# A change to a kernel

A Trainium2 kernel in Tile. Each change is traced through the code before it is run; then its result is given, and at the end why.

## The inputs

From the reference program:

~~~python
D_MODEL = 2048
BATCH = 1
SEQ = 512
DEPTH = 1
GRID_W = 64
CTX_LEN = 256
FOURIER_GROUPS = 4
FOURIER_GROUP_W = 128
FOURIER_W = FOURIER_GROUPS * FOURIER_GROUP_W
MLA_HEADS = 8
Q_RANK = 512
KV_RANK = 256
QK_NOPE = 128
QK_ROPE = 64
QK_HEAD = QK_NOPE + QK_ROPE
V_HEAD = 128
ROPE_THETA = 10000.0
AXIS_PAIRS = QK_ROPE // 4
Q_BLOCK = 128
CONV_W = 512
CONV_K = 3
N_BRANCH = 3
D_FF = ((8 * D_MODEL // 3 + 255) // 256) * 256
N_MOD = 6
RMS_EPS = 1e-6
OFF_F = 0
OFF_CQ = OFF_F + FOURIER_W
OFF_CKV = OFF_CQ + Q_RANK
OFF_KR = OFF_CKV + KV_RANK
OFF_CX = OFF_KR + QK_ROPE
OFF_CB = OFF_CX + CONV_W
OFF_CC = OFF_CB + CONV_W
OFF_G = OFF_CC + CONV_W
N_IN = OFF_G + N_BRANCH * D_MODEL
kernel_name = "hybrid_fourier_mla_shortconv_dit"
_first_inputs = setup_inputs
_narrow_inputs = setup_inputs
~~~

The reference program's inputs, by name, type and shape:

~~~text
x: float32 [1, 512, 2048]
c: float32 [1, 2048]
ctx: float32 [1, 256, 2048]
c_ctx: float32 [2048]
w_ada: float32 [1, 2048, 12288]
b_ada: float32 [1, 12288]
norm_mix: float32 [1, 2048]
norm_ffn: float32 [1, 2048]
w_in: float32 [1, 2048, 9024]
b_gate: float32 [1, 6144]
q_a_norm: float32 [1, 512]
kv_a_norm: float32 [1, 256]
w_uq: float32 [1, 512, 1536]
w_ukv: float32 [1, 256, 2048]
q_norm: float32 [1, 192]
k_norm: float32 [1, 192]
w_f_out: float32 [1, 512, 2048]
w_mla_out: float32 [1, 1024, 2048]
conv_w: float32 [1, 3, 512]
w_conv_out: float32 [1, 512, 2048]
w_out: float32 [1, 2048, 2048]
w_ffn_gate: float32 [1, 2048, 5632]
w_ffn_up: float32 [1, 2048, 5632]
w_ffn_down: float32 [1, 5632, 2048]
~~~

## The kernel

This version passes the check below. Parts that the changes do not touch are left out, as marked.

~~~python
import math
from contextlib import ExitStack
import concourse.bass as bass
import concourse.tile as tile
from concourse import mybir
from concourse.masks import make_identity
from concourse._compat import with_exitstack
F32 = mybir.dt.float32
F32R = mybir.dt.float32r
BF16 = mybir.dt.bfloat16
AF = mybir.ActivationFunctionType
ALU = mybir.AluOpType
AX = mybir.AxisListType
PS = bass.MemoryType.PSUM
DR = bass.MemoryType.DRAM
P = 128
T = 512
D = 2048
KT = D // P
NCTX = 256
DFF = 5632
H = 8
NOPE = 128
ROPE = 64
KEYS = T + NCTX
OFF_CQ, OFF_CKV, OFF_CX, OFF_CB, OFF_CC, OFF_G = 512, 1024, 1344, 1856, 2368, 2880
EPS = 1e-6
@with_exitstack
def hybrid_block(ctx: ExitStack, tc: tile.TileContext, I, out):
    nc = tc.nc
    mul, add, sub = ALU.mult, ALU.add, ALU.subtract
    w_ada, w_in = I["w_ada"][0], I["w_in"][0]
    w_uq, w_ukv = I["w_uq"][0], I["w_ukv"][0]
    const = ctx.enter_context(tc.tile_pool(name="const", bufs=1))
    tmp = ctx.enter_context(tc.tile_pool(name="tmp", bufs=3))
    small = ctx.enter_context(tc.tile_pool(name="small", bufs=2))
    ypool = ctx.enter_context(tc.tile_pool(name="ypool", bufs=8))
    dram = ctx.enter_context(tc.tile_pool(name="dram", bufs=1, space=DR))
    padr = ctx.enter_context(tc.tile_pool(name="padr", bufs=1, side="right"))
    for pool, n in ((const, 56), (padr, 56)):
        pad = pool.tile([P, n], F32, name="pad")
        nc.gpsimd.memset(pad, 0.0)
    def t2(name="t2"):
        return tmp.tile([P, 512], F32, tag="t2", name=name)
    def yt(name, dt):
        return ypool.tile([P, 2, 512], dt, tag="yt", name=name)
    def tk(t):
        return slice(t * P, (t + 1) * P)
    def split_load(src, a, n):
        raw = stage.tile([P, a, n], F32, tag="raw", name="raw")
        nc.sync.dma_start(raw, src)
        hi = stage.tile([P, a, n], F32R, tag="whi", name="whi")
        lo = stage.tile([P, a, n], F32R, tag="wlo", name="wlo")
        nc.scalar.copy(hi, raw)
        nc.vector.tensor_tensor(lo, raw, hi.bitcast(F32), op=sub)
        return hi, lo
    def wblk(w, k0, nk, c0, n):
        return split_load(w[k0 * P:(k0 + nk) * P, c0:c0 + n].rearrange("(k p) n -> p k n", p=P), nk, n)
    def mm3(ps, a, b, start, stop):
        nc.tensor.matmul(ps, a[0], b[0], start=start, stop=False)
        nc.tensor.matmul(ps, a[1], b[0], start=False, stop=False)
        nc.tensor.matmul(ps, a[0], b[1], start=False, stop=stop)
    def split_to(hi, lo, src):
        nc.scalar.copy(hi, src)
        nc.vector.tensor_tensor(lo, src, hi.bitcast(F32), op=sub)
    ident = const.tile([P, P], F32, name="ident")
    make_identity(nc, ident)
    ones = const.tile([P, P], F32, name="ones")
    nc.vector.memset(ones, 1.0)
    mhalf = const.tile([P, 8], F32, name="mhalf")
    nc.vector.memset(mhalf, -0.5)
    cols = const.tile([P, P], F32, name="cols")
    cols2 = const.tile([P, P], F32, name="cols2")
    C_C, C_CC, C_NM, C_NF, C_BG, C_QA, C_KVA, C_QN, C_KN = 0, 16, 32, 48, 64, 112, 116, 118, 119
    C2_BA, C2_CW = 0, 96
    def rsq(dst, v):
        nc.gpsimd.tensor_tensor(dst, v, mhalf[:, :v.shape[-1]], op=ALU.pow)
    silc = const.tile([P, 32], F32, name="silc")
    modc = const.tile([P, 4, 16], F32, name="modc")
    a2 = const.tile([P, 16], F32, name="a2")
    AL = const.tile([P, KT, 2], F32, name="AL")
    SH = const.tile([P, KT, 2], F32, name="SH")
    gqk = const.tile([P, 1], F32, name="gqk")
    st_q = const.tile([P, 4], F32, name="st_q")
    rcq = const.tile([P, 4], F32, name="rcq")
    rcq2 = const.tile([P, 4], F32, name="rcq2")
    st_kv = const.tile([P, 6], F32, name="st_kv")
    rkv = const.tile([P, 6], F32, name="rkv")
    rkv2 = const.tile([P, 6], F32, name="rkv2")
    krss = const.tile([P, 6], F32, name="krss")
    krot = const.tile([P, 6, ROPE], F32, name="krot")
    spx = [dram.tile([P, 2, 512], F32, name=f"spx{i}") for i in range(8)]
    spa = [dram.tile([P, 512], F32, name=f"spa{i}") for i in range(KT)]
    spg = [dram.tile([P, 512], F32, name=f"spg{i}") for i in range(KT)]
    spn = [[dram.tile([P, 2, 512], F32, name=f"spn{c}_{i}") for i in range(8)] for c in range(3)]
    spf = [dram.tile([P, 3, 256], F32, name=f"spf{i}") for i in range(DFF // 256)]
    spt = [dram.tile([P, 2, 4, 256], F32, name=f"spt{i}") for i in range(DFF // 256)]
    actx = ExitStack()
    actp = actx.enter_context(tc.tile_pool(name="act1", bufs=16, reuse_waits="tile"))
    stage = actx.enter_context(tc.tile_pool(name="stage1", bufs=3, reuse_waits="tile"))
    sx = ExitStack()
    spool = sx.enter_context(tc.tile_pool(name="spool", bufs=6, reuse_waits="tile"))
    rx = ExitStack()
    rawpool = rx.enter_context(tc.tile_pool(name="rawpool", bufs=5, side="right", reuse_waits="tile"))
    psx = ExitStack()
    psp = psx.enter_context(tc.tile_pool(name="ps0", bufs=5, space=PS, reuse_waits="tile"))
    def bank(tag, name, bufs):
        return psp.tile([P, 512], F32, tag=tag, name=name, bufs=bufs)
    def act(name, dt):
        return actp.tile([P, 2, 512], dt, tag="act", name=name)
    order = ExitStack()
    order.enter_context(tc.manual_schedule(engines={mybir.EngineType.SP}))
    xs = small.tile([P, 4, 2], F32, name="xs", bufs=1)
    xT = [yt(f"xT{i}", F32) for i in range(8)]
    def load_tok(src, nt, half, ss, poolf):
        r = []
        for t in range(nt):
            x = poolf()
            nc.sync.dma_start(x, src[t * P:(t + 1) * P, half * 1024:(half + 1) * 1024])
            r.append(x)
        tok_stats(r, half, ss)
        return r
    def tok_stats(r, half, ss):
        for t, x in enumerate(r):
            junk = tmp.tile([P, 1024], BF16, tag="junk", name="junk", bufs=1)
            nc.scalar.activation(junk, x, AF.Square, accum_out=ss[:, t, half:half + 1])
    xr_ = [load_tok(I["x"][0], 4, 0, xs, lambda: spool.tile([P, 1024], F32, tag="s", name="xtok")),
           load_tok(I["x"][0], 4, 1, xs, lambda: actp.tile([P, 1024], F32, tag="act", name="xtok"))]
    rows = t2("rows")
    rows2 = t2("rows2")
    def load_rows(dst, r0, ap, n):
        (nc.scalar if dst is rows else nc.gpsimd).dma_start(dst[r0:r0 + n, :P], ap)
# ... lines 133 to 143 left out
    def x_tr(half):
        r = xr_[half]
        for k in range(8):
            kt = half * 8 + k
            pt = bank("tp", "ptx", 2)
            for t in range(4):
                nc.tensor.transpose(pt[:, t * P:(t + 1) * P], r[t][:, k * P:(k + 1) * P], ident)
            if half == 0 or k % 2 == 0:
                nc.vector.tensor_copy(xT[kt // 2][:, kt % 2], pt)
            else:
                nc.scalar.copy(xT[kt // 2][:, kt % 2], pt)
# ... lines 155 to 163 left out
    cst = [actp.tile([P, 8, P], F32R, tag="act", name=f"cst{i}") for i in range(2)]
# ... lines 165 to 171 left out
    def bcast_rows(dst, rs, n):
        pt = bank("tp", "ptb", 2)
        for t in range(n):
            dg = small.tile([P, P], F32, tag="dg", name="dg", bufs=2)
            nc.vector.tensor_scalar(dg, ident, rs[:, t:t + 1], None, op0=mul)
            nc.tensor.matmul(pt[:, t * P:(t + 1) * P], ones, dg, start=True, stop=True)
        nc.vector.tensor_copy(dst, pt[:, :n * P])
    def row_rstd(ss, n, width):
        ms = small.tile([P, 8], F32, tag="ms", name="ms")
        nc.vector.tensor_tensor(ms[:, :n], ss[:, :, 0], ss[:, :, 1], op=add)
        nc.vector.tensor_scalar(ms[:, :n], ms[:, :n], 1.0 / width, EPS, op0=mul, op1=add)
        rs = small.tile([P, 8], F32, tag="rs", name="rs")
        rsq(rs[:, :n], ms[:, :n])
        return rs
    rbc = spool.tile([P, 512], F32, tag="rbc", name="rbc", bufs=1)
# ... lines 187 to 191 left out
    rbc_c = spool.tile([P, NCTX], F32, tag="rbcc", name="rbc_c", bufs=1)
    POOL_UNITS = (0, 2, 4)
    fps = [bank("ps", f"fps{t}", 5) for t in range(4)]
    fq = []
    def f_step(n=1):
        for _ in range(n):
            if fq:
                c, j, t, fw = fq.pop(0)
                mm3(fps[t], (hh[c][:, j, tk(t)], hl[c][:, j, tk(t)]), fw,
                    c == 0 and j == 0, c == 7 and j == 1)
    for c in range(8):
        gv = bank("gv", "gv", 1) if c % 2 else bank("ps", "gv", 5)
        late = []
        for k2 in range(8):
            if k2 % 2:
                raw = stage.tile([P, 2, 2, 256], F32, tag="raw", name="raws")
            else:
                raw = rawpool.tile([P, 2, 2, 256], F32, tag="raws", name="raws", bufs=4)
            for s in range(2):
                nc.sync.dma_start(raw[:, :, s], w_ada[k2 * 256:(k2 + 1) * 256, s * D + c * 256:s * D + (c + 1) * 256]
                                  .rearrange("(k p) n -> p k n", p=P))
            rf = raw.rearrange("p k s n -> p k (s n)")
            hi = stage.tile([P, 2, 512], F32R, tag="whi", name="whi")
            lo = stage.tile([P, 2, 512], F32R, tag="wlo", name="wlo")
            nc.scalar.copy(hi, rf)
            eng = nc.gpsimd if k2 in POOL_UNITS else nc.vector
            eng.tensor_tensor(lo, rf, hi.bitcast(F32), op=sub)
            for j in range(2):
                kt = 2 * k2 + j
                nc.tensor.matmul(gv, cst[kt // 8][:, kt % 8], hi[:, j], start=kt == 0, stop=False)
            late.append((k2, lo))
            f_step()
            if len(late) > 1 or k2 == 7:
                for u, lo in late:
                    for j in range(2):
                        kt = 2 * u + j
                        nc.tensor.matmul(gv, cst[kt // 8][:, kt % 8], lo[:, j], start=False, stop=kt == KT - 1)
                late = []
        g4 = t2("g4")
# ... lines 231 to 234 left out
        gs = small.tile([P, 4, 2, 2], F32, tag="gs", name="gs")
        nc.vector.tensor_copy(gs.rearrange("p a b c -> p (a b c)"), pt[:, :16])
        g2 = small.tile([P, 4, 2], F32, tag="g2", name="g2")
# ... lines 238 to 253 left out
        rawf = stage.tile([P, 2, 512], F32, tag="raw", name="rawf")
        nc.sync.dma_start(rawf, w_in[2 * c * P:2 * (c + 1) * P, 0:512].rearrange("(k p) n -> p k n", p=P))
        for j in range(2):
            fhi = rawpool.tile([P, 512], F32R, tag="fhi", name="fhi", bufs=3)
            flo = rawpool.tile([P, 512], F32R, tag="flo", name="flo", bufs=3)
            split_to(fhi, flo, rawf[:, j])
            fq += [(c, j, t, (fhi, flo)) for t in range(4)]
    f_step(8)
    Fh = [spool.tile([P, 2, 512], F32R, tag="s", name=f"Fh{i}") for i in range(2)]
    Fl = [spool.tile([P, 2, 512], F32R, tag="s", name=f"Fl{i}") for i in range(2)]
    for t in range(4):
        split_to(Fh[t // 2][:, t % 2], Fl[t // 2][:, t % 2], fps[t])
    def hk(kt, sl=slice(None)):
        return hh[kt // 2][:, kt % 2, sl], hl[kt // 2][:, kt % 2, sl]
    mod_steps = []
    mod_acc = [None]
    def mod_step(b, kt):
        raw = stage.tile([P, 1024], F32, tag="raw", name="raw")
        nc.sync.dma_start(raw, w_ada[kt * P:(kt + 1) * P, 2 * D + b * 1024:2 * D + (b + 1) * 1024])
        if kt == 0:
            mod_acc[0] = apool.tile([P, 1024], F32, tag="macc", name="macc", bufs=1)
            nc.vector.tensor_scalar(mod_acc[0], raw, silc[:, 0:1], None, op0=mul)
        else:
            nc.vector.scalar_tensor_tensor(mod_acc[0], raw, silc[:, kt:kt + 1], mod_acc[0], op0=mul, op1=add)
        if kt == KT - 1:
            acc = mod_acc[0]
            pt = bank("tp", "ptm", 2)
            hi = stage.tile([P, 2, 512], F32R, tag="whi", name="mhi")
            lo = stage.tile([P, 2, 512], F32R, tag="wlo", name="mlo")
            split_to(hi, lo, acc.rearrange("p (a n) -> p a n", a=2))
            for i in range(2):
                nc.tensor.matmul(pt, sel[:, i], hi[:, i], start=i == 0, stop=False)
                nc.tensor.matmul(pt, sel[:, i], lo[:, i], start=False, stop=i == 1)
            r2 = t2("r2")
            nc.vector.tensor_copy(r2[:2], pt[:2])
# ... lines 289 to 298 left out
    def mods(n=1):
        for _ in range(n):
            if mod_steps:
                mod_step(*mod_steps.pop(0))
    rx.close()
    cqx = ExitStack()
    cqp = cqx.enter_context(tc.tile_pool(name="cqp", bufs=4, side="right", reuse_waits="tile"))
    cqr = [spool.tile([P, 2, 512], F32, tag="s", name=f"cqr{i}") for i in range(2)]
    ctok = [[None, None], [None, None]]
    cqps = [bank("ps", f"cqp{t}", 5) for t in range(4)]
    for k2 in range(8):
        w = wblk(w_in, 2 * k2, 2, OFF_CQ, 512)
        nc.sync.dma_start(spx[k2], xT[k2])
        if 2 <= k2 < 6:
            i, t = (k2 - 2) // 2, k2 % 2
            ctok[i][t] = ypool.tile([P, 1024], F32, tag="yt", name="ctok")
            nc.sync.dma_start(ctok[i][t], I["ctx"][0][tk(t), i * 1024:(i + 1) * 1024])
        for j in range(2):
            kt = 2 * k2 + j
            for t in range(4):
                mm3(cqps[t], hk(kt, tk(t)), (w[0][:, j], w[1][:, j]), kt == 0, kt == KT - 1)
    for t in range(4):
        junk = tmp.tile([P, 1024], BF16, tag="junk", name="junk", bufs=1)
# ... lines 322 to 326 left out
    cqT = [[cqp.tile([P, 512], F32R, tag="cq3", name=f"cqT{j}{s}", bufs=8) for s in range(2)] for j in range(4)]
# ... lines 328 to 335 left out
    cs = small.tile([P, 2, 2], F32, name="cs", bufs=1)
# ... lines 337 to 339 left out
    for q in range(4):
        hch[q] = ypool.tile([P, 4, NCTX], F32R, tag="yt", name=f"hch{q}")
        hcl[q] = ypool.tile([P, 4, NCTX], F32R, tag="yt", name=f"hcl{q}")
# ... lines 343 to 357 left out
    for k2 in range(8):
        w = wblk(w_in, 2 * k2, 2, OFF_CKV, 320)
        for j in range(2):
            kt = 2 * k2 + j
            ww = (w[0][:, j], w[1][:, j])
            for t in range(6):
                lhs = hk(kt, tk(t)) if t < 4 else (hch[kt // 4][:, kt % 4, tk(t - 4)], hcl[kt // 4][:, kt % 4, tk(t - 4)])
                mm3(kvp[t][:, :320], lhs, ww, kt == 0, kt == KT - 1)
    kvr = [spool.tile([P, 3, 320], F32, tag="s", name=f"kvr{i}") for i in range(2)]
    for t in range(6):
        junk = tmp.tile([P, 1024], BF16, tag="junk", name="junk", bufs=1)
# ... lines 369 to 373 left out
    psp = psx.enter_context(tc.tile_pool(name="ps1", bufs=6, space=PS, reuse_waits="tile"))
    gx = ExitStack()
    gpool = gx.enter_context(tc.tile_pool(name="gpool", bufs=8, side="right", reuse_waits="tile"))
# ... lines 377 to 380 left out
    def rope_tables(pool, gain, name):
        cs = t2("rcs")[:, :256].rearrange("p (t s f) -> p t s f", t=4, s=2)
        nc.sync.dma_start(cs, I["rope"].rearrange("(t p) (s f) -> p t s f", p=P, s=2))
        gb = const.tile([P, ROPE], F32, name="gb" + name)
        nc.sync.dma_start(gb, gain[0, NOPE:].partition_broadcast(P))
        C = pool.tile([P, 4, ROPE], F32, tag="C" + name, name="C" + name, bufs=1)
        S = pool.tile([P, 4, ROPE], F32, tag="S" + name, name="S" + name, bufs=1)
# ... lines 388 to 392 left out
        nc.vector.tensor_tensor(S[:, :, 32:], cs[:, :, 1], g1, op=mul)
        return C, S, gb
    Ck, Sk, gk = rope_tables(gpool, I["k_norm"], "k")
    for t in range(6):
        kr = kvr[t // 3][:, t % 3, 256:320]
        if t < 4:
            a = small.tile([P, 2, ROPE], F32, tag="ra", name="ra")
            b = small.tile([P, 2, ROPE], F32, tag="rb", name="rb")
# ... lines 401 to 403 left out
            nc.vector.tensor_tensor(krot[:, t], a[:, 0], b[:, 0], op=add)
        else:
            nc.vector.tensor_tensor(krot[:, t], kr, gk, op=mul)
    ckvT = [[cqp.tile([P, KEYS], F32R, tag="cq2", name=f"ckvT{j}{s}", bufs=4) for s in range(2)] for j in range(2)]
# ... lines 408 to 417 left out
    TH = T // 2 + 2
    G = [ypool.tile([P, 2, 2, 272], F32R, tag="yt", name=f"G{g}")[:, :, :, :TH] for g in range(4)]
    for tr in range(2):
        gp = [bank("ps", f"gp{g}", 6) for g in range(4)]
        for u in range(2):
            w = split_load(I["dft_t"][tr, u * 256:(u + 1) * 256].rearrange("(k p) n -> p k n", p=P), 2, TH)
            for j in range(2):
                t = 2 * u + j
                for g in range(4):
                    gsl = tk(g)
                    mm3(gp[g][:, :TH], (Fh[u][:, j, gsl], Fl[u][:, j, gsl]), (w[0][:, j], w[1][:, j]), t == 0, t == 3)
        for g in range(4):
            split_to(G[g][:, 0, tr], G[g][:, 1, tr], gp[g][:, :TH])
    dc = split_load(I["dft_c"].rearrange("s p n -> p s n"), 2, P)
    fTh = [yt(f"fTh{i}", F32R) for i in range(2)]
    fTl = [yt(f"fTl{i}", F32R) for i in range(2)]
    for g in range(4):
        pa = bank("ps", "pa", 6)
        pb = bank("ps", "pb", 6)
        mm3(pa[:, :TH], (dc[0][:, 0], dc[1][:, 0]), (G[g][:, 0, 0], G[g][:, 1, 0]), True, True)
        mm3(pb[:, :TH], (dc[0][:, 1], dc[1][:, 1]), (G[g][:, 0, 1], G[g][:, 1, 1]), True, True)
        sa = t2("sa")
        f = t2("f")
        nc.scalar.copy(sa[:, :257], pa[:, :257])
        nc.vector.tensor_tensor(f[:, :257], sa[:, :257], pb[:, :257], op=sub)
        nc.vector.tensor_tensor(f[:, 257:512], sa[:, 255:0:-1], pb[:, 255:0:-1], op=add)
        split_to(fTh[g // 2][:, g % 2], fTl[g // 2][:, g % 2], f)
    gx.close()
    sx.close()
    kv0p = cqx.enter_context(tc.tile_pool(name="kv0p", bufs=2, side="right", reuse_waits="tile"))
    ax = ExitStack()
    apool = ax.enter_context(tc.tile_pool(name="apool", bufs=2, side="right", reuse_waits="tile"))
    sel = apool.tile([P, 2, P], F32R, tag="sel", bufs=1, name="sel")
# ... lines 451 to 453 left out
    def proj_pair(w, c0, nkt, rhs, name, side=0):
        pp = [bank("ps", name, 6) for _ in range(2)]
        for k0 in range(0, nkt, 4):
            ww = wblk(w, k0, 4, c0, 256)
            mods(side)
            for k in range(4):
                kt = k0 + k
                for n in range(2):
                    mm3(pp[n], (ww[0][:, k, tk(n)], ww[1][:, k, tk(n)]), rhs(kt), kt == 0, kt == nkt - 1)
        return pp
    vTh = [yt(f"vTh{i}", F32R) for i in range(2)]
    vTl = [yt(f"vTl{i}", F32R) for i in range(2)]
    for i in range(2):
        cc = proj_pair(w_in, OFF_CC + 256 * i, KT, hk, "pcc", 1)
        cx = proj_pair(w_in, OFF_CX + 256 * i, KT, hk, "pcx", 1)
        ys = []
        for n in range(2):
            ct = 2 * i + n
            wv = [cols2[:, C2_CW + 4 * k + ct:C2_CW + 4 * k + ct + 1] for k in range(3)]
            uu = apool.tile([P, 512], F32, tag="cu", name="cu", bufs=2)
            yy = apool.tile([P, 512], F32, tag="cy", name="cy", bufs=2)
# ... lines 475 to 481 left out
        for n in range(2):
            nc.vector.tensor_tensor(ys[n], ys[n], cb[n], op=mul)
            split_to(vTh[i][:, n], vTl[i][:, n], ys[n])
    def fk(kt):
        return fTh[kt // 2][:, kt % 2], fTl[kt // 2][:, kt % 2]
    def vk(kt):
        return vTh[kt // 2][:, kt % 2], vTl[kt // 2][:, kt % 2]
    def gate(b, j, n, pp):
        s = apool.tile([P, 512], F32, tag="sg", name="sg", bufs=4)
        nc.scalar.activation(s, pp, AF.Sigmoid, bias=cols[:, C_BG + b * 16 + 2 * j + n:C_BG + b * 16 + 2 * j + n + 1])
        return s
    for j in range(8):
        c0 = 256 * j
# ... lines 495 to 502 left out
        for n in range(2):
            nc.vector.tensor_tensor(s2[n], s2[n], yc[n], op=mul)
            nc.gpsimd.tensor_tensor(s0[n], s0[n], s2[n], op=add)
            nc.sync.dma_start(spa[2 * j + n], s0[n])
        g1 = proj_pair(w_in, OFF_G + D + c0, KT, hk, "pg1", 1)
        for n in range(2):
            s1 = gate(1, j, n, g1[n])
            nc.sync.dma_start(spg[2 * j + n], s1)
    mods(200)
    raw = stage.tile([P, 2, 512], F32, tag="raw", name="raw")
    nc.sync.dma_start(raw, w_ukv[:, :512].rearrange("(k p) n -> p k n", p=P))
    kv0 = [kv0p.tile([P, 2, 512], F32R, tag="kv0", name=f"kv0{s}", bufs=2) for s in range(2)]
    split_to(kv0[0], kv0[1], raw)
    ax.close()
    actx.close()
    psx.close()
    bx = ExitStack()
    bpool = bx.enter_context(tc.tile_pool(name="bpool", bufs=4, reuse_waits="tile"))
    stage = bx.enter_context(tc.tile_pool(name="stageb", bufs=2, reuse_waits="tile"))
    rpool = bx.enter_context(tc.tile_pool(name="rpool", bufs=2, side="right", reuse_waits="tile"))
    psx = ExitStack()
    psp = psx.enter_context(tc.tile_pool(name="ps2", bufs=2, space=PS, reuse_waits="tile"))
    Cq, Sq, _ = rope_tables(rpool, I["q_norm"], "q")
    heads, attn = {}, []
    def prep(hp):
        kT = [bpool.tile([P, 4, KEYS], F32R, tag="kT", name=f"kT{s}") for s in range(2)]
        vv = [[bpool.tile([P, 3, 2, P], F32R, tag="vh", name=f"vh{u}"),
               kv0p.tile([P, 3, 2, P], F32R, tag="kv0", name=f"vl{u}", bufs=2) if hp == H // 2 - 1
               else ypool.tile([P, 3, 2, P], F32R, tag="yt", name=f"vl{u}")] for u in range(2)]
        qT = [bpool.tile([P, 4 - 2 * s, 512], F32R, tag=f"qT{s}", name=f"qT{s}", bufs=2) for s in range(2)]
        sq = small.tile([P, 4, 2], F32, tag="sq", name="sq")
        qsc = small.tile([P, 4, 2], F32, tag="qsc", name="qsc")
        heads[hp] = (qT, kT, vv, qsc)
        W = {}
        def kv_mm(t):
            if t == 0:
                W["kv"] = kv0 if hp == 0 else wblk(w_ukv, 0, 2, hp * 512, 512)
            kvw = W["kv"]
            if hp == 0 and t % 2:
                ps = psp.tile([P, 2, 512], F32, tag="sc", name="kvps", bufs=2)[:, 0]
            else:
                ps = bank("mm", "kvps", 2)
            for kt in range(2):
                mm3(ps, (ckvT[kt][0][:, tk(t)], ckvT[kt][1][:, tk(t)]), (kvw[0][:, kt], kvw[1][:, kt]), kt == 0, kt == 1)
            p3 = ps.rearrange("p (h s d) -> p h s d", h=2, s=2)
            ss = small.tile([P, 2], F32, tag="kss", name="kss")
            junk = tmp.tile([P, 1024], BF16, tag="junk", name="junk", bufs=1)
# ... lines 550 to 552 left out
            rk = small.tile([P, 2], F32, tag="rk", name="rk")
# ... lines 554 to 557 left out
            kn = small.tile([P, 2], F32, tag="kn", name="kn")
            nc.gpsimd.tensor_scalar(kn, rk, rkv[:, t:t + 1], None, op0=mul)
            ks = t2("ks")
            for h in range(2):
                nc.scalar.activation(ks[:, tk(h)], p3[:, h, 0], AF.Copy, scale=kn[:, h:h + 1])
                nc.gpsimd.tensor_scalar(ks[:, 256 + P * h:256 + P * h + P].rearrange("p (u d) -> p u d", u=2),
                                        krot[:, t].unsqueeze(1).broadcast_to([P, 2, ROPE]), rk[:, h:h + 1], None, op0=mul)
            return ks
        def kv_tr(t, ks):
            pt = bank("tp", "ptk", 2)
            for i in range(4):
                nc.tensor.transpose(pt[:, tk(i)], ks[:, tk(i)], ident)
            pn = pt[:, :256].rearrange("p (a b) -> p a b", a=2)
            kh, kl = kT[0][:, :2, tk(t)], kT[1][:, :2, tk(t)]
            nc.scalar.activation(kh, pn, AF.Copy, scale=gqk)
            nc.vector.scalar_tensor_tensor(kl, pn, gqk, kh.bitcast(F32), op0=mul, op1=sub)
            split_to(kT[0][:, 2:, tk(t)], kT[1][:, 2:, tk(t)], pt[:, 256:].rearrange("p (a b) -> p a b", a=2))
        def q_mm(t):
            if t == 0:
                W["q"] = [wblk(w_uq, 2 * i, 2, hp * 384, 384) for i in range(2)]
            if hp == 0 and t % 2:
                ps = psp.tile([P, 2, 512], F32, tag="sc", name="qps", bufs=2)[:, 0]
            else:
                ps = bank("mm", "qps", 2)
            for kt in range(4):
                w = W["q"][kt // 2]
                mm3(ps[:, :384], (cqT[kt][0][:, tk(t)], cqT[kt][1][:, tk(t)]), (w[0][:, kt % 2], w[1][:, kt % 2]), kt == 0, kt == 3)
            p3 = ps[:, :384].rearrange("p (h d) -> p h d", h=2)
            junk = tmp.tile([P, 1024], BF16, tag="junk", name="junk", bufs=1)
# ... lines 587 to 590 left out
            ra = small.tile([P, 2, ROPE], F32, tag="ra", name="ra")
            rb = small.tile([P, 2, ROPE], F32, tag="rb", name="rb")
# ... lines 593 to 596 left out
            nc.vector.tensor_tensor(qs[:, 256:].rearrange("p (h u d) -> p h u d", h=2, u=2),
                                    ra.unsqueeze(2).broadcast_to([P, 2, 2, ROPE]),
                                    rb.unsqueeze(2).broadcast_to([P, 2, 2, ROPE]), op=add)
            return qs
        def q_tr(t, qs):
            pt = bank("tp", "ptq", 2)
# ... lines 603 to 615 left out
        for mmf, trf, n in ((kv_mm, kv_tr, 6), (q_mm, q_tr, 4)):
            for t in range(n):
# ... lines 618 to 620 left out
                prev = (trf, t, r)
                yield
        prev[0](*prev[1:])
        yield
    def scores(i):
        hp, h, qt = i // 8, i // 4 % 2, i % 4
        qT, kT, vv, qsc = heads[hp]
        sc = psp.tile([P, 2, 512], F32, tag="sc", name="sc", bufs=2)
        for half in range(2):
            ksl = slice(384 * half, 384 * half + 384)
            o = sc[:, half, :384]
            mm3(o, (qT[0][:, h, tk(qt)], qT[1][:, h, tk(qt)]), (kT[0][:, h, ksl], kT[1][:, h, ksl]), True, False)
            for s in range(2):
                nc.tensor.matmul(o, qT[0][:, 2 + h, tk(qt)], kT[s][:, 2 + h, ksl], start=False, stop=s == 1)
        s3 = sc[:, :, :384]
        mx = small.tile([P, 1], F32, tag="mx", name="mx")
        nc.vector.reduce_max(mx, s3, axis=AX.XY)
        nb = small.tile([P, 1], F32, tag="nb", name="nb")
        nc.vector.tensor_scalar(nb, mx, qsc[:, qt, h:h + 1], -1.0, op0=mul, op1=mul)
        pr = rpool.tile([P, 2, 384], F32, tag="pr", name="pr")
        sm = small.tile([P, 1], F32, tag="sm", name="sm")
        nc.scalar.activation(pr, s3, AF.Exp, bias=nb, scale=qsc[:, qt, h:h + 1], accum_out=sm)
        ri = small.tile([P, 1], F32, tag="ri", name="ri")
        nc.vector.reciprocal(ri, sm)
        nc.vector.tensor_scalar(pr, pr, ri, None, op0=mul)
        return pr
    def transp(i, pr, PT):
        for half in range(2):
            pt = bank("tp", "ptp", 2)
            for b in range(3):
                nc.tensor.transpose(pt[:, tk(b)], pr[:, half, tk(b)], ident)
            p3t = pt[:, :384].rearrange("p (a b) -> p a b", a=3)
            split_to(PT[half][0][:, :, tk(i % 2)], PT[half][1][:, :, tk(i % 2)], p3t)
    def weigh(i, PT):
        hp, h, qp = i // 8, i // 4 % 2, i % 4 // 2
        vv = heads[hp][2]
        if hp == len(attn):
            attn.append((yt(f"ath{hp}", F32R), yt(f"atl{hp}", F32R)))
        av = bank("mm", "avps", 2)
        for kt in range(6):
            v = vv[kt // 3]
            mm3(av[:, :256], (v[0][:, kt % 3, h], v[1][:, kt % 3, h]), (PT[kt // 3][0][:, kt % 3], PT[kt // 3][1][:, kt % 3]),
                kt == 0, kt == 5)
        o = slice(256 * qp, 256 * qp + 256)
        split_to(attn[hp][0][:, h, o], attn[hp][1][:, h, o], av[:, :256])
    for _ in prep(0):
        pass
    NI = 4 * H
# ... lines 669 to 671 left out
    for i in range(NI):
        if i % 8 == 0 and i // 8 + 1 < H // 2:
            nxt = prep(i // 8 + 1)
        if i % 2 == 0:
            PTs[i // 2] = [[rpool.tile([P, 3, 256], F32R, tag=f"PT{s}", name=f"PT{s}", bufs=3) for s in range(2)]
                           for _ in range(2)]
        if i + 1 < NI:
            prs[i + 1] = scores(i + 1)
        if i % 2 == 0 and i > 0:
            weigh(i - 1, PTs.pop(i // 2 - 1))
        transp(i, prs.pop(i), PTs[i // 2])
        next(nxt, None)
        if i % 8 in (1,3,5,6):
            next(nxt, None)
    weigh(NI - 1, PTs.pop(NI // 2 - 1))
    psx.close()
    bx.close()
    cqx.close()
    act2x = ExitStack()
    actp = act2x.enter_context(tc.tile_pool(name="act2", bufs=16, reuse_waits="tile"))
    stage = act2x.enter_context(tc.tile_pool(name="stage2", bufs=3, reuse_waits="tile"))
    ex = ExitStack()
    ep = ex.enter_context(tc.tile_pool(name="ep1", bufs=2, side="right", reuse_waits="tile"))
    psx = ExitStack()
    psp = psx.enter_context(tc.tile_pool(name="ps3", bufs=6, space=PS, reuse_waits="tile"))
    def ak(kt):
        return attn[kt // 2][0][:, kt % 2], attn[kt // 2][1][:, kt % 2]
    mh, ml = [], []
    for j in range(8):
# ... lines 701 to 703 left out
        for n in range(2):
            g = ep.tile([P, 512], F32, tag="lg", name="lg", bufs=4)
            a = ep.tile([P, 512], F32, tag="la", name="la", bufs=4)
            nc.sync.dma_start(g, spg[2 * j + n])
            nc.sync.dma_start(a, spa[2 * j + n])
            ld.append((g, a))
        ym = proj_pair(I["w_mla_out"][0], 256 * j, 8, ak, "pym")
        for n in range(2):
            g, a = ld[n]
            nc.vector.tensor_tensor(g, g, ym[n], op=mul)
            nc.gpsimd.tensor_tensor(a, a, g, op=add)
            split_to(mh[j][:, n], ml[j][:, n], a)
    def mk(kt):
        return mh[kt // 2][:, kt % 2], ml[kt // 2][:, kt % 2]
    ex.close()
    MS = (0, 3, 2, 5, 4, 6, 1)
    FO = (0, 2, 6, 4, 3, 1, 5)
    wg, wu, wd = I["w_ffn_gate"][0], I["w_ffn_up"][0], I["w_ffn_down"][0]
    NP = DFF // 256
    CH = ((0, 6), (6, 8), (14, 8))
    wx = ExitStack()
    wpool = wx.enter_context(tc.tile_pool(name="wforms", bufs=3, side="right", reuse_waits="tile"))
    raws, forms = {}, {}
    seq = [[("u" if w else "g", j, "h", (wg, wu)[w], 0, 8) for w in (0, 1)] for j in range(NP)]
    seq = [seq[0]] + [[b] for p in seq[1:-1] for b in p] + [seq[-1]]
    for q, (p0, n_p) in enumerate(CH):
        d = [(q, j, q, wd, 2 * p0, n_p) for j in range(8)]
        seq += [d[0:2]] + [[b] for b in d[2:6]] + ([d[6:8]] if q < 2 else [[b] for b in d[6:8]])
    G = []
    for bs in seq:
        G += [(b, c) for c in range(bs[0][5] // 2) for b in bs]
    def load_w(i):
        if i < len(G):
            (_, j, _, w, r0, _), c = G[i]
            r0 = (r0 + 4 * c) * P
            raws[i] = wpool.tile([P, 2, 4, P], F32, tag="raw", name="raw", bufs=2)
            nc.sync.dma_start(raws[i].rearrange("p u (b q) n -> p (u b) (q n)", b=2),
                              w[r0:r0 + 4 * P, 256 * j:256 * j + 256].rearrange("(k p) n -> p k n", p=P))
    def form_w(i):
        if i < len(G):
            r = raws.pop(i)
            f = wpool.tile([P, 2, 4, P], F32, tag="wsum", name="wsum", bufs=2)
            nc.gpsimd.tensor_tensor(f[:, :, 0:2], r[:, :, 1:3], r[:, :, 3:4].broadcast_to([P, 2, 2, P]), op=add)
            nc.gpsimd.tensor_tensor(f[:, :, 2], f[:, :, 0], r[:, :, 2], op=add)
            nc.gpsimd.tensor_tensor(f[:, :, 3], f[:, :, 2], r[:, :, 0], op=add)
            hi = wpool.tile([P, 2, 7, P], F32R, tag="fhi", name="whi")
            lo = wpool.tile([P, 2, 7, P], F32R, tag="flo", name="wlo")
            split_to(hi[:, :, 0:3], lo[:, :, 0:3], r[:, :, 0:3])
            split_to(hi[:, :, 3:7], lo[:, :, 3:7], f)
            forms[i] = (hi, lo)
    ex = ExitStack()
    ep = ex.enter_context(tc.tile_pool(name="ep2", bufs=2, side="right", reuse_waits="tile"))
    xa = [None] * 8
    sqa = ep.tile([P, 512], F32, tag="sqa", name="sqa", bufs=1)
    nc.vector.scalar_tensor_tensor(a2, modc[:, 2], 1.0, cols[:, C_NF:C_NF + 16], op0=add, op1=mul)
    pms = bank("tp", "pms", 2)
    def mk(kt):
        return mh[kt // 2][:, kt % 2], ml[kt // 2][:, kt % 2]
    def sumsq(s, start, stop):
        for t in range(4):
            nc.tensor.matmul(pms[:, t:t + 1], s[:, tk(t)], ones[:, :1], start=start and t == 0, stop=stop and t == 3)
    order = ExitStack()
    for j in range(8):
        xr = ep.tile([P, 2, 512], F32, tag="xr", name="xr", bufs=1)
        nc.sync.dma_start(xr, spx[j])
        if j == 7:
            sumsq(sqa, True, False)
        po = proj_pair(I["w_out"][0], 256 * j, KT, mk, "pwo")
        xn = ep.tile([P, 2, 512], F32, tag="xn", name="xn", bufs=1)
        xa[j] = yt(f"xa{j}", F32)
        if j == 7:
            order.enter_context(tc.manual_schedule())
            load_w(3)
            load_w(4)
        for n in range(2):
            kt = 2 * j + n
            nc.vector.scalar_tensor_tensor(xn[:, n], po[n], modc[:, 0, kt:kt + 1], xr[:, n], op0=mul, op1=add)
            if kt == 0:
                nc.scalar.activation(sqa, xn[:, n], AF.Square)
            else:
                s = t2("sq2")
                nc.scalar.activation(s, xn[:, n], AF.Square)
                if j < 7:
                    nc.gpsimd.tensor_tensor(sqa, sqa, s, op=add)
                else:
                    sumsq(s, False, n == 1)
        for n in range(2):
            nc.scalar.activation(xa[j][:, n], xn[:, n], AF.Copy, scale=a2[:, 2 * j + n:2 * j + n + 1])
        nc.sync.dma_start(spn[0][j], xn)
        if j in (3, 4, 5):
            load_w(j - 3)
            form_w(j - 3)
    ms = small.tile([P, 8], F32, tag="ms", name="ms")
    nc.vector.tensor_scalar(ms[:, :4], pms[:, :4], 1.0 / D, EPS, op0=mul, op1=add)
    rs = small.tile([P, 8], F32, tag="rs", name="rs")
    rsq(rs[:, :4], ms[:, :4])
    rb2 = bank("tp", "ptb", 2)
    for t in range(4):
        dg = ep.tile([P, P], F32, tag="dg2", name="dg2", bufs=4)
        nc.vector.tensor_scalar(dg, ident, rs[:, t:t + 1], None, op0=mul)
        nc.tensor.matmul(rb2[:, tk(t)], ones, dg, start=True, stop=True)
    rbs = tmp.tile([P, 512], F32, tag="junk", name="rbs", bufs=1)
    def norm(c, rb):
        h = xa[c]
        if c == 0:
            for j in range(2):
                nc.vector.tensor_tensor(h[:, j], h[:, j], rb, op=mul)
        else:
            nc.vector.tensor_tensor(h, h, rb.unsqueeze(1).broadcast_to([P, 2, 512]), op=mul)
        for j in range(2):
            nc.scalar.activation(h[:, j], h[:, j], AF.Identity, bias=modc[:, 1, 2 * c + j:2 * c + j + 1])
# ... lines 815 to 820 left out
    mpool = mx_.enter_context(tc.tile_pool(name="mpool", bufs=8, reuse_waits="tile"))
    psx = ExitStack()
    psp = psx.enter_context(tc.tile_pool(name="ps4", bufs=2, space=PS, reuse_waits="tile"))
    mv, arr = {}, {}
    def load_t(q, p):
        m = mv[q, p] = mpool.tile([P, 2, 7, 256], F32R, tag="mv", name=f"mv{p}")
        arr[q, p] = yt("araw", F32).rearrange("p a (b n) -> p (a b) n", b=2)
        nc.sync.dma_start(arr[q, p][:, 0:3], spf[CH[q][0] + p])
        nc.sync.dma_start(m[:, :, 3:7].bitcast(F32), spt[CH[q][0] + p])
    def split_t(q, p):
        m = mv[q, p]
        split_to(m[:, 0, 0:3], m[:, 1, 0:3], arr.pop((q, p))[:, 0:3])
    def sums(b):
        ta = t2("ta").rearrange("p (a n) -> p a n", a=2)
        tb = t2("tb").rearrange("p (a n) -> p a n", a=2)
        nc.gpsimd.tensor_tensor(ta, b[:, 3:4].broadcast_to([P, 2, 256]), b[:, 1:3], op=sub)
        return ta, tb
    def sums2(b, ta, tb):
        nc.vector.tensor_tensor(tb[:, 1], b[:, 1], ta[:, 1], op=sub)
        nc.vector.tensor_tensor(tb[:, 0], b[:, 0], tb[:, 1], op=sub)
    def split_sums(h, l, ta, tb):
        nc.scalar.copy(h[:, 1:3], ta)
        nc.scalar.copy(h[:, 0:4:3], tb)
        nc.vector.tensor_tensor(l[:, 1:3], ta, h[:, 1:3].bitcast(F32), op=sub)
        nc.vector.tensor_tensor(l[:, 0:4:3], tb, h[:, 0:4:3].bitcast(F32), op=sub)
    def form_h(p):
        b = xa[p].rearrange("p k (h t) -> p (k h) t", h=2)
        m = mv["h", p] = mpool.tile([P, 2, 7, 256], F32R, tag="mv", name=f"mv{p}")
        if p == 0:
            split_to(m[:, 0, 0:2], m[:, 1, 0:2], b[:, 0:2])
            split_to(m[:, 0, 2], m[:, 1, 2], b[:, 2])
            t = sums(b)
        else:
            t = sums(b)
            split_to(m[:, 0, 0:3], m[:, 1, 0:3], b[:, 0:3])
        if p < 6:
            norm(p + 2, rbs)
        sums2(b, *t)
        split_sums(m[:, 0, 3:7], m[:, 1, 3:7], *t)
    def products(sp, hi, lo, q, c, n_p):
        for u in range(2):
            m = mv[q, 2 * c + u]
            first, last = c + u == 0, 2 * c + u == n_p - 1
            for f in FO:
                o = sp[:, f]
                nc.tensor.matmul(o, hi[:, u, f], m[:, 0, MS[f]], start=first and f % 2 == 0, stop=False, skip_group_check=True)
                nc.tensor.matmul(o, lo[:, u, f], m[:, 0, MS[f]], start=False, stop=False, skip_group_check=True)
                nc.tensor.matmul(o, hi[:, u, f], m[:, 1, MS[f]], start=False, stop=last, skip_group_check=True)
    def recombine(sp, out):
        wk = yt("wk", F32).rearrange("p a (b n) -> p (a b) n", b=2)
        nc.scalar.copy(wk[:, 0], sp[:, 2])
        nc.vector.tensor_tensor(wk[:, 1], sp[:, 5], wk[:, 0], op=sub)
        nc.vector.tensor_tensor(wk[:, 2:4], sp[:, 3:5], wk[:, 1:2].broadcast_to([P, 2, 256]), op=add)
        nc.vector.tensor_tensor(out[:, 0], sp[:, 0], wk[:, 0], op=add)
        nc.vector.tensor_tensor(out[:, 1], sp[:, 6], wk[:, 2], op=sub)
        nc.vector.tensor_tensor(out[:, 2], sp[:, 1], wk[:, 3], op=add)
        nc.vector.tensor_tensor(out[:, 3], sp[:, 4], wk[:, 2], op=add)
    halves = {}
    def load_x(kind, j):
        xds[j] = yt("xd", F32)
        nc.sync.dma_start(xds[j], spn[kind][j])
    def close_block(kind, j, sp, wait):
        o = yt("fo", F32)
        ob = o.rearrange("p a (b n) -> p (a b) n", b=2)
        recombine(sp, ob)
        if kind == "g":
            yield
            nc.scalar.activation(ob, ob, AF.Silu)
            halves[j] = ob
        elif kind == "u":
            yield
            g = halves.pop(j)
            nc.gpsimd.tensor_tensor(g, g, ob, op=mul)
            nc.sync.dma_start(spf[j], g[:, 0:3])
            yield
            t = sums(g)
            sums2(g, *t)
            yield
            h, l = [yt(n, F32R).rearrange("p a (b n) -> p (a b) n", b=2) for n in ("th", "tl")]
            split_sums(h, l, *t)
            nc.sync.dma_start(spt[j][:, 0], h.bitcast(F32))
            nc.sync.dma_start(spt[j][:, 1], l.bitcast(F32))
        else:
            xd = xds.pop(j)
            if wait:
                for n in range(2):
                    kt = 2 * j + n
                    nc.vector.scalar_tensor_tensor(xd[:, n], o[:, n], modc[:, 3, kt:kt + 1], xd[:, n], op0=mul, op1=add)
                if kind < 2:
                    nc.sync.dma_start(spn[kind + 1][j], xd)
                    return
                for _ in range(wait):
                    yield
            pt = (sp if wait else psp.tile([P, 8, 256], F32, tag="sp", name="pto"))[:, 0:4]
            ot = yt("ot", F32).rearrange("p a (b n) -> p (a b) n", b=2)
            for n in range(2):
                if not wait:
                    kt = 2 * j + n
                    nc.vector.scalar_tensor_tensor(xd[:, n], o[:, n], modc[:, 3, kt:kt + 1], xd[:, n], op0=mul, op1=add)
                for t in range(4):
                    nc.tensor.transpose(pt[:, t, n * P:(n + 1) * P], xd[:, n, tk(t)], ident)
            nc.scalar.copy(ot[:, 0:2], pt[:, 0:2])
            if wait:
                nc.scalar.copy(ot[:, 2:4], pt[:, 2:4])
            else:
                nc.vector.tensor_copy(ot[:, 2:4], pt[:, 2:4])
            nc.sync.dma_start(out[:, 256 * j:256 * j + 256].rearrange("(t p) d -> p t d", p=P), ot)
    beside, xds = {}, {}
    def at(i, *w):
        beside.setdefault(i, []).append(w)
    for p in range(2, 8):
        at(p - 2, form_h, p)
    for q in range(3):
        i0 = next(i for i, (b, c) in enumerate(G) if b[0] == q)
        n0 = (-6, -5, -4, -2, -1, 1, 2, 4) if q != 1 else (-8, -7, -4, -3, -2, 0, 1, 3)
        for p in range(CH[q][1]):
            at(i0 + n0[p], load_t, q, p)
            at(i0 + n0[p] + 1, split_t, q, p)
    norm(1, rbs)
    form_h(0)
    form_h(1)
    sps, closing = {}, []
    for i, (b, c) in enumerate(G):
        for x in list(closing):
            if next(x, 0) == 0:
                closing.remove(x)
        if i:
            load_w(i + 4)
            form_w(i + 2)
        for w in beside.pop(i, ()):
            w[0](*w[1:])
        if c == 0:
            sps[b[:2]] = psp.tile([P, 8, 256], F32, tag="sp", name="pf" + {"g": "g", "u": "u"}.get(b[0], "d"))
        last = c == b[5] // 2 - 1
        if last and b[0] not in ("g", "u"):
            load_x(b[0], b[1])
        products(sps[b[:2]], *forms.pop(i), b[2], c, b[5])
        if last:
            closing.append(close_block(b[0], b[1], sps.pop(b[:2]), 0 if i == len(G) - 1 else 1 if b[1] == 0 else 2))
    for x in closing:
        for _ in x:
            pass
    order.close()
    psx.close()
    mx_.close()
    wx.close()
_INS = ["x", "c", "ctx", "c_ctx", "w_ada", "b_ada", "norm_mix", "norm_ffn", "w_in", "b_gate", "q_a_norm", "kv_a_norm",
        "w_uq", "w_ukv", "q_norm", "k_norm", "w_f_out", "w_mla_out", "conv_w", "w_conv_out", "w_out",
        "w_ffn_gate", "w_ffn_up", "w_ffn_down"]
def _tables():
    import numpy as np
    t = np.arange(T)
    inv = (np.float32(10000.0) ** (-np.arange(16, dtype=np.float32) / np.float32(16))).astype(np.float32)
    ang = np.concatenate([(t // 64)[:, None].astype(np.float32) * inv, (t % 64)[:, None].astype(np.float32) * inv], axis=1)
    rope = np.concatenate([np.cos(ang), np.sin(ang)], axis=1).astype(np.float32)
    a = 2 * np.pi * ((t[:, None] * np.arange(T // 2 + 2)[None]) % T) / T
    dft_t = np.stack([np.cos(a), np.sin(a)]).astype(np.float32)
    n = np.arange(P)
    b = 2 * np.pi * ((n[:, None] * n[None]) % P) / P
    dft_c = (np.stack([np.cos(b), np.sin(b)]) / math.sqrt(T * P)).astype(np.float32)
    return {"rope": rope, "dft_t": dft_t, "dft_c": dft_c}
def kernel(**inputs):
    import numpy as _np
    import concourse.bacc as _bacc
    import concourse.tile as _tile
    from concourse import mybir as _mybir
    from concourse.bass_utils import run_bass_kernel_spmd as _run
    nc = _bacc.Bacc("TRN2", target_bir_lowering=False, num_devices=1, dynamic_dma_scratch_size=2048)
    arrays, aps = {}, {}
    given = {n: inputs[n] for n in _INS}
    given.update(_tables())
    for name, v in given.items():
        a = _np.ascontiguousarray(v)
        arrays[f"in_{name}_dram"] = a
        aps[name] = nc.dram_tensor(f"in_{name}_dram", a.shape, _mybir.dt.from_np(a.dtype), kind="ExternalInput").ap()
    o = nc.dram_tensor("out_0_dram", (T, D), _mybir.dt.from_np(_np.dtype("float32")), kind="ExternalOutput").ap()
    with _tile.TileContext(nc, schedule_with_timeline_sim=True) as tc:
        hybrid_block(tc, aps, o)
    r = _run(nc, [arrays], core_ids=[0])
    return r.results[0]["out_0_dram"].reshape(1, T, D)
~~~

## The check

Each version is built for the chip and then run in the instruction-level simulator with its race detector on. The run must end, and the outputs must be finite and agree with the reference within bounds. A version can fail by a data race, a semaphore race, a deadlock, NaN or inf, wrong values, a read of memory that it has not written, or a refusal by the build. The simulator fills memory that was never written with NaN and refuses most reads of bytes that still belong to an earlier tile. Tile gives a tile its slot at its first write; tiles of one tag take their slots in the order in which the code first writes them, while other ready work may be reordered; a deadlock over slots is found when the kernel is built. The race detector takes semaphore waits and drains, with what follows from them, as order. Queue order serves between TensorE's matmuls and transposes, except in the row-tile case below; on another engine it does not order a compute instruction's write after an earlier compute instruction's read, whatever the distance. It also counts as data races, when nothing orders them, two engines on one PSUM bank and 32-partition quadrant, reads included; two matmuls from different row tiles of one tiling mode into one bank and quadrant; and two Pool instructions in which different Q7 cores both read or both write the same 16 partitions, the cores being counted from each operand's start partition. A wait on an engine's compute instruction covers its earlier compute instructions. Most reads of SBUF or PSUM bytes last written under another tensor's name are refused, padding included.

## Change 1, to the kernel above

~~~diff
--- before.py
+++ after.py
@@ -732,6 +732,7 @@
     G = []
     for bs in seq:
         G += [(b, c) for c in range(bs[0][5] // 2) for b in bs]
+    PL = 8
     def load_w(i):
         if i < len(G):
             (_, j, _, w, r0, _), c = G[i]
@@ -742,15 +743,18 @@
     def form_w(i):
         if i < len(G):
             r = raws.pop(i)
+            hi = wpool.tile([P, 2, 7, P], F32R, tag="fhi", name="whi")
+            lo = wpool.tile([P, 2, 7, P], F32R, tag="flo", name="wlo")
+            forms[i] = (hi, lo)
+            if i < PL:
+                split_to(hi[:, :, 0:4], lo[:, :, 0:4], r)
+                return
             f = wpool.tile([P, 2, 4, P], F32, tag="wsum", name="wsum", bufs=2)
             nc.gpsimd.tensor_tensor(f[:, :, 0:2], r[:, :, 1:3], r[:, :, 3:4].broadcast_to([P, 2, 2, P]), op=add)
             nc.gpsimd.tensor_tensor(f[:, :, 2], f[:, :, 0], r[:, :, 2], op=add)
             nc.gpsimd.tensor_tensor(f[:, :, 3], f[:, :, 2], r[:, :, 0], op=add)
-            hi = wpool.tile([P, 2, 7, P], F32R, tag="fhi", name="whi")
-            lo = wpool.tile([P, 2, 7, P], F32R, tag="flo", name="wlo")
             split_to(hi[:, :, 0:3], lo[:, :, 0:3], r[:, :, 0:3])
             split_to(hi[:, :, 3:7], lo[:, :, 3:7], f)
-            forms[i] = (hi, lo)
     ex = ExitStack()
     ep = ex.enter_context(tc.tile_pool(name="ep2", bufs=2, side="right", reuse_waits="tile"))
     xa = [None] * 8
@@ -847,16 +851,27 @@
         b = xa[p].rearrange("p k (h t) -> p (k h) t", h=2)
         m = mv["h", p] = mpool.tile([P, 2, 7, 256], F32R, tag="mv", name=f"mv{p}")
         if p == 0:
-            split_to(m[:, 0, 0:2], m[:, 1, 0:2], b[:, 0:2])
-            split_to(m[:, 0, 2], m[:, 1, 2], b[:, 2])
-            t = sums(b)
+            for j in range(2):
+                split_to(m[:, 0, 2 * j:2 * j + 2], m[:, 1, 2 * j:2 * j + 2], b[:, 2 * j:2 * j + 2])
         else:
-            t = sums(b)
-            split_to(m[:, 0, 0:3], m[:, 1, 0:3], b[:, 0:3])
+            split_to(m[:, 0, 0:4], m[:, 1, 0:4], b)
         if p < 6:
             norm(p + 2, rbs)
+    def form_hs(p):
+        b = xa[p].rearrange("p k (h t) -> p (k h) t", h=2)
+        m = mv["h", p]
+        t = sums(b)
         sums2(b, *t)
         split_sums(m[:, 0, 3:7], m[:, 1, 3:7], *t)
+    def plain(sp, hi, lo, c):
+        for u in range(2):
+            m = mv["h", 2 * c + u]
+            for k in range(2):
+                for n in range(2):
+                    q = 2 * k + n
+                    mm3(sp[:, 2 * n:2 * n + 2].rearrange("p a n -> p (a n)"), (hi[:, u, q], lo[:, u, q]),
+                        [m[:, x, 2 * k:2 * k + 2].rearrange("p a n -> p (a n)") for x in range(2)],
+                        c + u + k == 0, c == 3 and u + k == 2)
     def products(sp, hi, lo, q, c, n_p):
         for u in range(2):
             m = mv[q, 2 * c + u]
@@ -879,9 +894,28 @@
     def load_x(kind, j):
         xds[j] = yt("xd", F32)
         nc.sync.dma_start(xds[j], spn[kind][j])
+    def spill(j, g):
+        nc.sync.dma_start(spf[j], g[:, 0:3])
+        yield
+        t = sums(g)
+        sums2(g, *t)
+        yield
+        h, l = [yt(n, F32R).rearrange("p a (b n) -> p (a b) n", b=2) for n in ("th", "tl")]
+        split_sums(h, l, *t)
+        nc.sync.dma_start(spt[j][:, 0], h.bitcast(F32))
+        nc.sync.dma_start(spt[j][:, 1], l.bitcast(F32))
     def close_block(kind, j, sp, wait):
+        if (kind, j) == ("u", 0):
+            g = halves.pop(j)
+            nc.vector.tensor_tensor(g, g, sp[:, 0:4], op=mul)
+            yield from spill(j, g)
+            return
         o = yt("fo", F32)
         ob = o.rearrange("p a (b n) -> p (a b) n", b=2)
+        if (kind, j) == ("g", 0):
+            nc.scalar.activation(ob, sp[:, 0:4], AF.Silu)
+            halves[j] = ob
+            return
         recombine(sp, ob)
         if kind == "g":
             yield
@@ -891,15 +925,7 @@
             yield
             g = halves.pop(j)
             nc.gpsimd.tensor_tensor(g, g, ob, op=mul)
-            nc.sync.dma_start(spf[j], g[:, 0:3])
-            yield
-            t = sums(g)
-            sums2(g, *t)
-            yield
-            h, l = [yt(n, F32R).rearrange("p a (b n) -> p (a b) n", b=2) for n in ("th", "tl")]
-            split_sums(h, l, *t)
-            nc.sync.dma_start(spt[j][:, 0], h.bitcast(F32))
-            nc.sync.dma_start(spt[j][:, 1], l.bitcast(F32))
+            yield from spill(j, g)
         else:
             xd = xds.pop(j)
             if wait:
@@ -930,6 +956,8 @@
         beside.setdefault(i, []).append(w)
     for p in range(2, 8):
         at(p - 2, form_h, p)
+    for p in range(8):
+        at(p + 2, form_hs, p)
     for q in range(3):
         i0 = next(i for i, (b, c) in enumerate(G) if b[0] == q)
         n0 = (-6, -5, -4, -2, -1, 1, 2, 4) if q != 1 else (-8, -7, -4, -3, -2, 0, 1, 3)
@@ -954,7 +982,10 @@
         last = c == b[5] // 2 - 1
         if last and b[0] not in ("g", "u"):
             load_x(b[0], b[1])
-        products(sps[b[:2]], *forms.pop(i), b[2], c, b[5])
+        if i < PL:
+            plain(sps[b[:2]], *forms.pop(i), c)
+        else:
+            products(sps[b[:2]], *forms.pop(i), b[2], c, b[5])
         if last:
             closing.append(close_block(b[0], b[1], sps.pop(b[:2]), 0 if i == len(G) - 1 else 1 if b[1] == 0 else 2))
     for x in closing:
~~~

### Trace

1. The hunks in order.
 - `PL = 8` is a new constant.
 - `form_w`: `hi`/`lo` (tags `fhi`/`flo`, [P,2,7,P]) are now made first. For `i < 8` only indices 0:4 are filled, straight from `r`, and `wsum` is not used.
 - `form_h`: now fills indices 0:4 of `mv`. The sums move to the new `form_hs`, which writes 3:7 and takes two `t2` tiles.
 - `plain`: 24 matmuls per call into `sp[:, 0:4]`.
 - `spill`: the old spill body, moved into a generator. It uses `t2` (via `sums`) and `yt`.
 - `close_block`: special cases for ("u",0) and ("g",0), without `recombine`.
 - The `at` table: `form_hs(p)` at i = p + 2.
 - The main loop: `plain` for i < 8.

2. Does `i < PL` pick exactly two blocks? `seq[0]` holds g0 and u0 with 8 row tiles, so c runs 0..3 and G begins (g0,0),(u0,0),(g0,1),(u0,1)...(g0,3),(u0,3). That is i = 0..7. G[8] is (g1,0), since the middle pairs are split into single blocks. `PL` matches both special cases.

3. Are `plain`'s indices right? `load_w` writes `raw` through "p u (b q) n -> p (u b) (q n)", so `r[:, u, 2b+q]` is row tile 4c+2u+b, column half q. `plain` takes `q = 2 * k + n`, so row tile 4c+2u+k, column half n. `mv["h", 2c+u]` index 2k:2k+2 is feature tile 2(2c+u)+k with both token halves, 512 columns. The contraction tiles agree.
 The output `sp[:, 2n:2n+2]` is 512 fp32, one 2 KiB bank: bank 0 for n=0, bank 1 for n=1. The result order (n, token half) equals the four-slice layout that `recombine` gives `out`.

4. Do the accumulation flags hold? `start` is true at c=u=k=0, once for each n, and each n has its own bank, so neither first matmul clears the other's written-bits; the Trainium skill's PSUM page confines that clearing to the bank and quadrants being written. `stop` comes at c=3, u=k=1. g0 and u0 alternate in different `sp` tiles of four banks each. Closed.

5. Are `mv` bytes written before they are read, and not overwritten too early? `form_h(0)` and `form_h(1)` run before the loop, `form_h(p)` at i = p-2 after that. `plain` reads p=2c, 2c+1 at i=2c and 2c+1: p=2 is made at 0 and first read at 2; p=7 is made at 5 and first read at 6.
 `form_hs(p)` overwrites index 3 at i=p+2. For p=0 that is 2, after the reads at 0 and 1; for p=2 it is 4, after 2 and 3; for p=7 it is 9, after 6 and 7. The first `products` reads are at i=8 (p 0,1), 9 (2,3), 10 (4,5), 11 (6,7), each after its `form_hs`. The order is sound, and Tile tracks the overwrite.

6. Do the longer-lived `xa` tiles block `yt` (8 slots)? `xa[p]` is now last read at i=p+2. The next `yt` is `fo` for g0, at i=7, when xa0..xa4 have finished in program order. `th`/`tl` come at i=10, after all eight. Enough slots are free.

7. Operand legality: the Silu reads PSUM on ScalarE and writes SBUF. The u0 multiply is on VectorE with one PSUM input, `sp[:, 0:4]`, and one SBUF input, within the skill's limit of one PSUM tensor input. Then `g1` at i=8 needs the `sp` slot of g0, whose only reader (Silu) was issued at i=7. No fault there.

8. Now `t2`: `tmp = ... bufs=3` and `tmp.tile([P, 512], F32, tag="t2", ...)`. `sums` makes two such tiles, `ta` and `tb`. `form_hs` makes and finishes both inside one call. `spill` makes both, yields, and only in the following trip reads them through `split_sums`. Can the two overlap?

9. u0's generator is appended at the end of i=7. At the top of i=8 it runs the multiply and `spf` store, and stops at the first `yield`. `form_hs(6)` then runs whole in `beside`.
 At the top of i=9 the generator resumes: `t = sums(g)` and `sums2(g, *t)` write ta' and tb', then it stops. Both still have readers to come. Later in i=9, `at(p + 2, form_hs, p)` with p=7 runs: `sums` first-writes ta'' on Pool, and `sums2` first-writes tb'' on Vector. Only at the top of i=10 do the reads `split_sums(h, l, ta', tb')` come.

10. Count slots at i=9: ta', tb', ta'', tb'' are four live tiles in three slots. Once `form_hs(6)`'s tiles finish, ta', tb' and ta'' take all three. tb'' needs one of them back.
 - ta'' is last read by `form_hs(7)`'s own `split_sums`, after tb'' in that call; `sums2` also reads it to write tb''.
 - ta' and tb' are last read by `split_sums` at i=10.
 Could the scheduler pull that i=10 work ahead? `order.enter_context(tc.manual_schedule())` was entered at j == 7 without an engine list and closes only after the loop, so each engine keeps code order. The Vector write of tb'' precedes, on the Vector queue, the Vector `l[:, 1:3]` and `l[:, 0:4:3]` subtractions that read ta' and tb'. The write waits for a release that needs instructions behind it: a cycle.

11. Did the earlier code have this overlap? There `form_h` made its sums by i=5 and u0's spill sums came at i=10, so at most two loop `t2` tiles were live. Later u blocks close eight trips apart, with no `form_hs` left. The collision comes from p=7 landing on trip 9 together with a spill that now begins one trip sooner.

12. Remaining: `form_w` makes `wsum` from i=8 on, and `hi`/`lo` keep their order within their tags. For i<8 indices 4:7 stay unwritten, but `plain` reads only 0..3. Nothing more is found.

13. Weighing: arithmetic, bank use, `mv` and `yt` lifetimes close. The `t2` cycle is independent of data and is met while slots are assigned at build, before any simulated value. The forecast is a slot deadlock at trip i=9, with tb'' of `form_hs(7)` waiting on u0's spill tiles.

Verdict before the run: it deadlocks (chance of passing: 5 in 100).

### Result

The version deadlocked.

~~~text
DeadlockException: Deadlock detected!
Tile tb_12860 (needed by I-12862, InstTensorTensor from kernel.py::843) is waiting for a slot of tag 't2' of pool 'tmp' (bufs=3); all of that tag's slots are held by ta_12842, ta_12859, tb_12843.
If the tiles on a line above must be live at the same time, raise bufs= for their tag or give some of them another tag.
  line 1028, in kernel: with _tile.TileContext(nc, schedule_with_timeline_sim=True) as tc:
~~~

## Trying a fix

Steps 9 and 10 found this: ta_12842 and tb_12843 are the spill's pair, ta_12859 is `form_hs(7)`'s, and tb_12860 is the fourth tile for three `t2` slots. Scheduling `form_hs(7)` at trip 8, after its last plain read and before the spill's sums, separates them.

~~~diff
--- before.py
+++ after.py
@@ -958,5 +958,5 @@
         at(p - 2, form_h, p)
     for p in range(8):
-        at(p + 2, form_hs, p)
+        at(min(p + 2, 8), form_hs, p)
     for q in range(3):
         i0 = next(i for i, (b, c) in enumerate(G) if b[0] == q)
~~~

Both `form_hs(6)` and `form_hs(7)` now finish at i=8. The second's tb can wait for the first pair because that pair's readers come earlier in every queue. `plain` last reads `mv7` at i=7, and `products` first needs its sums at i=11. The spill then holds only two `t2` tiles across its yield. No space total grows; a different fault hidden behind the deadlock remains the main risk. Chance of passing: 88 in 100.

The patched version passed the check.

The run confirms that one trip's move of `form_hs(7)` removes the slot cycle and that no further fault shows in the check; the patched version was not run on a chip. The patch cures the fault and keeps the whole change. It gives up only the spacing of one `form_hs` per trip: two now stand on trip 8. A fourth `t2` slot would take 2 KiB more per partition and is untested.

## Why change 1 failed

The rule that decides the case is in the kernel's `bufs=3` for tag `t2` and in its order of work: a tile needs a slot at its first write, and that slot must not depend on work queued behind the write. Before the change, `form_h` made its last sums at i=5 and u0's spill made its own at i=10, so the pair held across the `yield` met no other `t2` pair.

On a chip. The build stops while the instructions are being ordered, so no program exists and nothing reaches a chip.

The trace in hindsight. Steps 8 to 10 decided the case, and they hold. Step 10's "each engine keeps code order" is an inference from the argument-free `manual_schedule()`, whose meaning is not printed; the deadlock fits it. Step 11's account of the earlier trips also recounts. Step 2's "8 row tiles" is false: the 8 in `seq[0]` counts pairs of row tiles, and four trips of four row tiles each cover the 16 row tiles of `w_ffn_gate` or `w_ffn_up`, as step 3's index 4c+2u+b has it. The range of c and the match with `PL` are still right.

The runs showed no second fault. The patched version leaves the matters of steps 2 to 4, 7 and 12 as they stand, and its pass is consistent with them. In step 5 the trip for p=7 becomes 8, and in step 6 the lifetime of xa7 ends one trip sooner.

To carry over. When a change moves work that takes tiles of a shared tag to another loop trip, or makes a generator that holds such tiles across a `yield` start earlier, list per trip which tiles of that tag still have later readers and compare the count with `bufs`.
